# A change to a kernel

A Trainium2 kernel in Tile for eight cores. Each change is traced through the code before it is run; then its result is given, and at the end why.

## The inputs

From the reference program:

~~~python
D_MODEL = 2048
BATCH = 1
SEQ = 256
DEPTH = 2
CHUNK = 64
Q_BLOCK = 128
SB_HEADS = 8
SB_HEAD_DIM = 128
SB_WIDTH = SB_HEADS * SB_HEAD_DIM
MLA_HEADS = 8
MLA_NOPE = 128
MLA_ROPE = 64
MLA_V = 128
MLA_Q_LORA = 768
MLA_KV_LORA = 512
ROPE_THETA = 10000.0
D_FF = 5632
CONV_WIDTH = 3
EPS = 1e-6
IN_SPLITS = [SB_WIDTH, SB_WIDTH, SB_WIDTH, MLA_Q_LORA, MLA_KV_LORA, MLA_ROPE, D_MODEL, D_MODEL]
IN_COLS = int(sum(IN_SPLITS))
kernel_name = "hybrid_stickbreak_mla_convffn"
_drawn_inputs = setup_float32
def setup_float32(seed: int = 0) -> dict:
    key = jax.random.key(0)
    ks = jax.random.split(key, 20)
    f32 = jnp.float32
    def w(k, shape, fan_in):
        return jax.random.normal(k, shape, f32) * (fan_in ** -0.5)
    def gain(k, shape):
        return 1.0 + 0.02 * jax.random.normal(k, shape, f32)
    return {
        "x": jax.random.normal(ks[0], (BATCH, SEQ, D_MODEL), f32),
        "norm1_g": gain(ks[1], (DEPTH, D_MODEL)),
        "w_in": w(ks[2], (DEPTH, D_MODEL, IN_COLS), D_MODEL),
        "b_gate": 0.02 * jax.random.normal(ks[3], (DEPTH, 2 * D_MODEL), f32),
        "q_norm_g": gain(ks[4], (DEPTH, MLA_Q_LORA)),
        "w_uq": w(ks[5], (DEPTH, MLA_Q_LORA, MLA_HEADS * (MLA_NOPE + MLA_ROPE)), MLA_Q_LORA),
        "kv_norm_g": gain(ks[6], (DEPTH, MLA_KV_LORA)),
        "w_ukv": w(ks[7], (DEPTH, MLA_KV_LORA, MLA_HEADS * (MLA_NOPE + MLA_V)), MLA_KV_LORA),
        "w_proj_sb": w(ks[8], (DEPTH, SB_WIDTH, D_MODEL), SB_WIDTH),
        "w_proj_mla": w(ks[9], (DEPTH, MLA_HEADS * MLA_V, D_MODEL), MLA_HEADS * MLA_V),
        "w_out": w(ks[10], (DEPTH, D_MODEL, D_MODEL), D_MODEL),
        "norm2_g": gain(ks[11], (DEPTH, D_MODEL)),
        "w_up": w(ks[12], (DEPTH, D_MODEL, 2 * D_FF), D_MODEL),
        "conv_w": w(ks[13], (DEPTH, CONV_WIDTH, 2 * D_FF), CONV_WIDTH),
        "conv_b": 0.02 * jax.random.normal(ks[14], (DEPTH, 2 * D_FF), f32),
        "w_down": w(ks[15], (DEPTH, D_FF, D_MODEL), D_FF),
        "final_g": gain(ks[16], (D_MODEL,)),
    }
def setup_float32(seed=0):
    import zlib
    import numpy as np
    out = dict(_drawn_inputs(seed))
    spreads = {}
    factors = {'norm1_g': 4.087,
     'b_gate': 8.0,
     'q_norm_g': 8.0,
     'kv_norm_g': 8.0,
     'norm2_g': 2.808,
     'conv_b': 2.821,
     'final_g': 2.899}
    for name, (base, spread) in spreads.items():
        noise = np.random.default_rng([zlib.crc32(name.encode()), seed]).standard_normal(out[name].shape)
        drawn = base * np.exp(spread * noise) if base else spread * noise
        out[name] = __import__('jax').numpy.asarray(drawn.astype(out[name].dtype))
    for name, factor in factors.items():
        out[name] = (out[name] * factor).astype(out[name].dtype)
    return out
def setup_inputs():
    return {k: jnp.asarray(v).astype(jnp.bfloat16) for k, v in setup_float32(0).items()}
~~~

## The kernel

This version passes the check below. Parts that the changes do not touch are left out, as marked.

~~~python
import numpy as np
import concourse.bass as bass
from concourse import mybir
BF = mybir.dt.bfloat16
F16 = mybir.dt.float16
F32 = mybir.dt.float32
U16 = mybir.dt.uint16
ACTF = mybir.ActivationFunctionType
ALU = mybir.AluOpType
AX = mybir.AxisListType
D = 2048
SEQ = 256
T = 128
NT = 16
FF = 704
EPS = 1e-6
# ... lines 17 to 31 left out
def rope_table():
    c = np.zeros((64, 512), np.float32)
    inv = 1.0 / (10000.0 ** (np.arange(0, 64, 2, dtype=np.float32) / 64))
    ang = np.arange(SEQ, dtype=np.float32)[:, None] * inv[None, :].astype(np.float32)
    cos, sin = np.cos(ang).T, np.sin(ang).T
    c[0:32, 0:256] = cos
    c[32:64, 0:256] = cos
# ... lines 39 to 44 stand in the diff
        self.deps, self.outs, self.level, self.done, self.start = set(), [], 0.0, None, None
def cost(t):
    if t.eng == "SP":
        return t.dma + 2.2
# ... lines 49 to 64 left out
BANKS = {"at": 2, "mm": 2, "ff": 3}
# ... lines 66 to 120 left out
def plan(tasks, res, cap, early=None, filler=None):
# ... lines 122 to 140 left out
    while len(order) < len(tasks) + fills or ev:
# ... lines 142 to 195 left out
        now, _, kind, t = heapq.heappop(ev)
# ... lines 197 to 211 left out
def kernel(tc, ins, outs):
    nc = tc.nc
    out = outs[0]
    V, A, PE = nc.vector, nc.scalar, nc.tensor
    pid = nc.sync.partition_id()
# ... lines 217 to 222 stand in the diff
        cst = es.enter_context(tc.sbuf_pool(name="cst", bufs=1))
        wp = es.enter_context(tc.sbuf_pool(name="wp", bufs=1))
        ex = es.enter_context(tc.sbuf_pool(name="ex", bufs=1))
        sb = es.enter_context(tc.sbuf_pool(name="sb", bufs=2))
        ps = es.enter_context(tc.psum_pool(name="ps", bufs=1))
        res, cap, tasks, group = {}, {}, [], ["in0"]
        def mk(pool, shape, dt, name, tag, bufs):
            assert name not in res, name
            res[name] = tag
            cap[tag] = BANKS.get(tag, bufs)
            return pool.tile(list(shape), dt, name=name, tag=tag, bufs=bufs)
# ... lines 234 to 239 left out
        def task(eng, dur, fn, r="", w="", dma=0.0, at=0.0):
            tasks.append(Task(len(tasks), eng, dur, fn, r.split(), w.split(), dma, at, group[0]))
# ... lines 242 to 256 left out
        def load(dst, src, key, us):
            j, sum_ = len(sizes) - 1, 0.0
            while j >= 0 and sum_ < depth[0]:
                sum_ += sizes[j]
                j -= 1
            behind = j if j >= 0 else None
            r = f"ld{j}" if j >= 0 else ""
            key += f" ld{len(sizes)}"
            sizes.append(us)
            task("SP", 0.06, lambda: dma_load(dst, src, behind), r, key, dma=us)
        def w4(shape, name, dt=BF):
            return mk(wp, shape, dt, name, "w4", W4)
        xtok = []
        for h in range(2):
            xt = mk(wp, [128, D], BF, f"xtok{h}", "w4", W4)
            load(xt[:], x_in[0, h * T:(h + 1) * T, :], f"xtok{h}", 1.46)
            xtok.append(xt)
        grow = cst.tile([16, 128], BF, name="grow")
        nc.scalar.dma_start(out=grow[:], in_=ins["norm1_g"][0].rearrange("(r c) -> r c", c=128))
        prow = cst.tile([128, 128], BF, name="prow")
# ... lines 277 to 291 stand in the diff
            ld(prow[18:22, :], ins["norm2_g"].rearrange("l (r c) -> (l r) c", c=128))
            ld(prow[22:26, :], ins["b_gate"][:, bass.ds(p2 * 256, 256)].rearrange("l (r c) -> l r c", c=128))
            ld(prow[26:30, :], ins["b_gate"][:, bass.ds(p2 * 256 + D, 256)].rearrange("l (r c) -> l r c", c=128))
            ld(prow[34:36, :], ins["final_g"].rearrange("(r c) -> r c", c=128))
            for which in range(2):
                base = p2 * FF + which * 5632
                main, rest = base + 64, base
                ld(prow[36 + which * 30:66 + which * 30, :],
                   ins["conv_w"][:, :, bass.ds(main, 640)].rearrange("l t (r c) -> (l t) r c", c=128))
                ld(prow[96 + which * 10:106 + which * 10, :],
                   ins["conv_b"][:, bass.ds(main, 640)].rearrange("l (r c) -> l r c", c=128))
                ld(prow[116:122, which * 64:which * 64 + 64],
                   ins["conv_w"][:, :, bass.ds(rest, 64)].rearrange("l t c -> (l t) c"))
                ld(prow[122:124, which * 64:which * 64 + 64], ins["conv_b"][:, bass.ds(rest, 64)])
        W = {}
        def load_win_c(l):
            w = ins["w_in"][l].rearrange("(t p) c -> p t c", p=128)
            for i in range(2):
                t = w4([128, 8, 256], f"m{i}_{l}")
                load(t[:], w[:, 8 * i:8 * i + 8, bass.ds(pid * 256 + OFF[3], 256)], f"m{i}_{l}", 1.56)
                W["m", i, l] = t
        def load_win_qkv(l):
            w = ins["w_in"][l].rearrange("(t p) c -> p t c", p=128)
# ... lines 315 to 324 left out
        def load_gates(l):
            w = ins["w_in"][l].rearrange("(t p) c -> p t c", p=128)
            for g in range(2):
                for kh in range(2):
                    t = w4([128, 8, 256], f"g{g}{kh}_{l}")
                    load(t[:], w[:, kh * 8:kh * 8 + 8, bass.ds(pid * 256 + OFF[6 + g], 256)], f"g{g}{kh}_{l}", 1.56)
                    W["g", g, kh, l] = t
        def load_mid(l):
            for n in ("w_proj_sb", "w_proj_mla"):
                t = w4([128, 8, 256], f"{n}_{l}")
                load(t[:], ins[n][l].rearrange("(t p) c -> p t c", p=128), f"{n}_{l}", 1.56)
                W[n, l] = t
            for kh in range(2):
                t = w4([128, 8, 256], f"wo{kh}_{l}")
                load(t[:], ins["w_out"][l].rearrange("(t p) c -> p t c", p=128)[:, kh * 8:kh * 8 + 8], f"wo{kh}_{l}", 1.56)
                W["out", kh, l] = t
        def load_up(l):
            w = ins["w_up"][l].rearrange("(t p) c -> p t c", p=128)
            for k in range(8):
                t = mk(wp, [128, 2, 2 * FF], BF, f"up{k}_{l}", "wu", 8)
                load(t[:, :, 640:704], w[:, 2 * k:2 * k + 2, bass.ds(pid * FF, 64)], f"up{k}_{l}:r", 0.2)
                load(t[:, :, 0:640], w[:, 2 * k:2 * k + 2, bass.ds(pid * FF + 64, 640)], f"up{k}_{l}:g", 0.95)
                load(t[:, :, 704:1408], w[:, 2 * k:2 * k + 2, bass.ds(pid * FF + 5632, 704)], f"up{k}_{l}:v", 1.05)
                W["up", k, l] = t
        def load_down(l):
            w = ins["w_down"][l].rearrange("(r x) c -> x r c", r=8)
            for k in range(6):
                if k < 5:
                    t = w4([128, 8, 256], f"dn{k}_{l}")
# ... lines 354 to 360 stand in the diff
        G.memset(identt[:], 0.0)
        G.affine_select(out=identt[:], in_=identt[:], compare_op=ALU.not_equal, fill=1.0, base=0,
                        pattern=[[-1, 128]], channel_multiplier=1)
# ... lines 364 to 370 stand in the diff
        V.tensor_copy(identb[:], identf)
        ident16 = cst.tile([128, 128], F16, name="ident16")
        V.tensor_copy(ident16[:], identf)
        negtri = cst.tile([128, 128], F16, name="negtri")
        G.memset(negtri[:], -1.0)
        G.affine_select(out=negtri[:], in_=negtri[:], compare_op=ALU.is_ge, fill=0.0, base=0,
                        pattern=[[-1, 128]], channel_multiplier=1)
        maskb = cst.tile([128, 128], BF, name="maskb")
        G.memset(maskb[:], 0.0)
        G.affine_select(out=maskb[:], in_=maskb[:], compare_op=ALU.is_gt, fill=NEG, base=0,
                        pattern=[[1, 128]], channel_multiplier=-1)
        chab = cst.tile([1, 256], BF, name="chab")
# ... lines 383 to 385 left out
        negone = cst.tile([128, 128], F16, name="negone")
        V.memset(negone[:], -1.0)
        onesf = cst.tile([128, 128], F32, name="onesf")
        V.memset(onesf[:], 1.0)
        cosT = rope[:, 0:256]
        sinT = rope[:, 256:512]
        g0 = cst.tile([128, 16], F32, name="g0")
# ... lines 393 to 410 stand in the diff
        for h in range(2):
            both[h] = ex.tile([128, 8 * C0 + 16 * T], F16, name=f"ev{h}")
            evc[h] = both[h][:, 0:8 * C0].rearrange("p (r c) -> p r c", r=8)
# ... lines 414 to 416 left out
            eva[h] = both[h][:, 0:48 * T].rearrange("p (r q t) -> p r q t", r=8, q=6)
            evx[h] = ex.tile([128, 8, 2 * T + 2], F16, name=f"evx{h}")
        pay_c = [cst.tile([128, C0], F16, name=f"payc{h}") for h in range(2)]
# ... lines 420 to 422 left out
        cc = es.enter_context(tc.collective(replica_groups=GROUPS, shared_outs=shared, sems=24 + 4 * len(SENDS)))
        sem_i = [0]
        def send(dst, src, pattern, key, rd, us, kind="repeat"):
# ... lines 426 to 429 left out
            task("POOL", 0.1, lambda: inc.append(
                cc.remote_dma_broadcast_einops(dst.bitcast(U16), src.bitcast(U16), remote_sem=s, **{kind: pattern})),
                rd, x, dma=us)
            task("POOL", 0.0, lambda: cc.wait_inc(s, inc[0], acquire=[dst]), x, key)
        MM = 0.066
        def bcast(ap, n, k):
# ... lines 436 to 445 stand in the diff
        def row_bcast(cols, name):
            k = len(cols)
            dg = mk(sb, [128, 2, 2, T], F16, "dg_" + name, "s1", 4)
            for i, (c, cn) in enumerate(cols):
                task("DVE", 0.2, lambda i=i, c=c: V.tensor_scalar(dg[:, 0, i], identf, c, None, ALU.mult), cn, f"dg_{name}:h{i}")
                task("DVE", 0.26, lambda i=i, c=c: V.scalar_tensor_tensor(dg[:, 1, i], identf, c, dg[:, 0, i], ALU.mult, ALU.subtract),
                     f"{cn} dg_{name}:h{i}", f"dg_{name}:l{i}")
            p = bank([128, 2, T], F32, "bp_" + name, "at", 2)
            def f():
                for x in range(2):
                    PE.matmul(p[:, 0:k], onesh[:], dg[:, x, 0:k], start=x == 0, stop=x == 1)
            task("PE", 2 * MM * k, f, " ".join(f"dg_{name}:{x}{i}" for i in range(k) for x in "hl"), "bp_" + name)
            r = mk(sb, [128, k, T], F32, name, f"rb{k}", 4 if k == 1 else 2)
            task("ACT", a_t(128 * k), lambda: A.copy(r[:], p[:, 0:k]), "bp_" + name, name)
            return r
        def mms(p, wx, n=None, first=True, last=True):
            for i, (a, b) in enumerate(wx):
                PE.matmul(p, a, b, start=first and i == 0, stop=last and i == len(wx) - 1, skip_group_check=True)
        rcol, rbc, hi, S = {}, {}, {}, {}
        def stage_in(h):
            xt = xtok[h]
            ss = small(f"ss0{h}", "ssc", 2)
            hi[h] = mk(sb, [128, NT, T], F16, f"hi{h}", "HL", 2)
            for b in range(4):
                p = bank([128, 4, T], BF, f"xtp{h}{b}", "at", 2)
                def tr(b=b, p=p):
                    for i in range(4):
                        t = b * 4 + i
                        PE.transpose(p[:, i], xt[:, t * 128:(t + 1) * 128], identb[:])
                task("PE", 0.43, tr, f"xtok{h}", f"xtp{h}{b}")
                xg = mk(sb, [128, 4, T], F32, f"xg{h}{b}", "cv", 2)
                g = g0[:, b * 4:b * 4 + 4].unsqueeze(2).broadcast_to([128, 4, T])
                task("DVE", 0.6, lambda p=p, g=g, xg=xg: V.tensor_tensor(xg[:], p[:], g, ALU.mult), f"xtp{h}{b}", f"xg{h}{b}")
                task("ACT", 0.5, lambda b=b, xg=xg: A.copy(hi[h][:, b * 4:b * 4 + 4], xg[:]), f"xg{h}{b}", f"hi{h}:{b}")
                task("DVE", 0.6, lambda b=b, xg=xg: V.tensor_tensor(
# ... lines 481 to 488 stand in the diff
            def tr():
                for j in range(2):
                    PE.transpose(p[:, j], xown[:, h, j * 128:(j + 1) * 128], identb[:])
            task("PE", 0.14, tr, "params", f"xop{h}")
            task("ACT", a_t(256), lambda: A.copy(xres[:, :, h * T:(h + 1) * T], p[:]), f"xop{h}", f"xres{h}")
# ... lines 494 to 500 left out
        def st_c(l, h):
            n = f"c{l}{h}"
            p = bank([128, 2, T], F32, "p" + n, "mm", 3)
            for b in range(4):
                for slot in range(2):
                    w = W["m", b // 2, l][:, :, 128 * slot:128 * slot + 128]
                    for part in range(2 - l):
                        def f(slot=slot, w=w, b=b, part=part):
                            mms(p[:, slot], [(w[:, t % 8], lo[h][:, t] if part else hT(l, h, t)) for t in range(4 * b, 4 * b + 4)],
                                first=slot == 0 and b == 0 and part == 0, last=b == 3 and part == 1 - l)
                        one = b == 0 and part == 0
                        task("PE", 4 * MM, f, f"m{b // 2}_{l}" + (f" evx{h}" if l else f" lo{h}:{b}" if part else f" hi{h}:{b}")
                             + (f" p{n}:first" if one and slot else ""), f"p{n}:{slot}" + (f" p{n}:first" if one and not slot else ""))
            rb, rn = rbc[h], rname[h][1]
            t1 = mk(sb, [128, 2, T], F32, "t1" + n, "s1", 4)
# ... lines 516 to 522 stand in the diff
                task("ACT", 0.3, lambda i=i, g=g, hi_=hi_: A.activation(pay[:, hi_], t1[:, i], ACTF.Identity, scale=g),
                     f"t1{n} par1", f"pc{h}:h{i}")
                if l == 0:
                    task("DVE", 0.26, lambda i=i, g=g, hi_=hi_, lo_=lo_: V.scalar_tensor_tensor(
                        pay[:, lo_], t1[:, i], g, pay[:, hi_], ALU.mult, ALU.subtract), f"t1{n} pc{h}:h{i}", f"pc{h}:l{i}")
            sp = bank([128, 2], F32, "sp" + n, "at", 2)
            def fst():
                for i in range(2):
                    PE.matmul(sp[:, i:i + 1], sq[:, i], onesf[:, 0:1], start=True, stop=True)
            task("PE", 0.14, fst, f"sq{n}", "sp" + n)
            cw = C0 if l == 0 else C1
            task("DVE", 0.08, lambda: V.tensor_copy(pay[:, cw - 4:cw].bitcast(F32), sp), "sp" + n, f"pc{h}:s")
            send(evc[h][:, :, 0:cw], pay[:, 0:cw], "R p f -> S p R f", f"evc{h}",
                 f"pc{h}:h0 pc{h}:h1 pc{h}:s" + (f" pc{h}:l0 pc{h}:l1" if l == 0 else ""), 2.95 if l == 0 else 1.47)
        def st_kr(l, h):
# ... lines 538 to 543 left out
            if l == 0:
                k0 = mk(sb, [64, T], F32, "k0" + n, "s05", 5)
                task("DVE", 0.2, lambda: V.tensor_tensor(k0[:], ev[0:64, 5, 0:T], ev[0:64, 5, 2 * T:3 * T], ALU.add), f"evc{h}", "k0" + n)
                k, kk = k0[:], "k0" + n
            else:
# ... lines 549 to 557 stand in the diff
            p = bank([128, 2, T], F32, "pqk" + n, "mm", 3)
            pv = bank([128, T], F32, "pv" + n, "mm", 3)
            for i in range(3):
                w = W["qkv", i, l]
                def f(i=i, w=w):
                    pairs = [(w[:, t], hT(l, h, t)) for t in range(NT)]
                    if i < 2:
                        mms(p[:, i], pairs)
                    else:
                        mms(pv, [(b, a) for a, b in pairs])
                task("PE", 16 * MM, f, f"qkv{i}_{l} " + hkey(l, h), f"pqk{n}:{i}" if i < 2 else f"pv{n}")
            if h == 0:
                S["kT", l] = mk(sb, [128, SEQ], F16, f"kT{l}", "kT", 1)
                S["v", l] = mk(sb, [128, 2, T], F16, f"v{l}", "v", 1)
            q = mk(sb, [128, T], F16, "qT" + n, "qT", 2)
            S["qT", l, h] = q
            rb, (rcn, rn) = rbc[h], rname[h]
            rc = rcol[h]
            task("DVE", 0.26, lambda: V.scalar_tensor_tensor(q[:], p[:, 0], float(128 ** -0.5), rb[:, 0], ALU.mult, ALU.mult),
                 f"pqk{n}:0 {rn}", "qT" + n)
            task("DVE", 0.2, lambda: V.tensor_tensor(S["kT", l][:, h * T:h * T + T], p[:, 1], rb[:, 0], ALU.mult),
                 f"pqk{n}:1 {rn}", f"kT{l}:{h}")
            task("DVE", 0.2, lambda: V.tensor_scalar(S["v", l][:, h], pv, rc[:], None, ALU.mult),
                 f"pv{n} {rcn}", f"v{l}:{h}")
        def st_sb(l, h):
# ... lines 583 to 585 left out
            kk = " ".join(f"kT{l}:{b}" for b in range(nb))
            vk = " ".join(f"v{l}:{b}" for b in range(nb))
            z = bank([128, 2, T], F32, "z" + n, "at", 2)
            def f():
                for kb in range(nb):
                    PE.matmul(z[:, kb], kT[:, kb * T:kb * T + T], q[:], start=kb == 0, stop=True, skip_group_check=True)
                PE.matmul(z[:, h], identb[:], maskb[:], start=False, stop=True, skip_group_check=True)
# ... lines 593 to 601 left out
            task("DVE", d_t(128 * nb), lambda: V.scalar_tensor_tensor(sp[:, 0:nb], z[:, 0:nb], 0.0, az[:, 0:nb], ALU.max, ALU.add),
                 f"z{n} az{n}:1", "spl" + n)
# ... lines 604 to 616 left out
            task("DVE", 0.2, lambda: V.tensor_copy(pay[:], o[:]), "osb" + n, "pays" + n)
            send(evs[h][:], pay[:], "R p f -> S p R f", f"evs{h}", "pays" + n, 0.73)
        def st_gate(l, h):
            n = f"{l}{h}"
            pg = [bank([128, 2, T], F32, f"pg{n}{g}", "mm", 3) for g in range(2)]
            for g in range(2):
                for j in range(2):
                    task("PE", 16 * MM, lambda g=g, j=j: mms(
                        pg[g][:, j], [(W["g", g, t // 8, l][:, t % 8, j * 128:j * 128 + 128], hT(l, h, t)) for t in range(NT)]),
                        f"g{g}0_{l} g{g}1_{l} " + hkey(l, h), f"pg{n}{g}:{j}")
            y = mk(sb, [128, 4, T], F32, "gy" + n, "cv", 2)
            rb, rn = rbc[h], rname[h][1]
            e = mk(sb, [128, 4, T], F32, "gate" + n, "gate", 2)
            for g in range(2):
                c = slice(2 * g, 2 * g + 2)
                task("DVE", 0.34, lambda c=c, g=g: V.tensor_tensor(y[:, c], pg[g], bcast(rb[:, 0], 128, 2), ALU.mult),
                     f"pg{n}{g}:0 pg{n}{g}:1 {rn}", f"gy{n}:{g}")
                for j in range(2):
                    cc_ = g * 4 + l * 2 + j
                    task("ACT", 0.3, lambda g=g, j=j, cc_=cc_: A.activation(
                        e[:, g * 2 + j], y[:, g * 2 + j], ACTF.Exp, scale=-1.0, bias=nbg[:, cc_:cc_ + 1]),
                        f"gy{n}:{g} par", f"gate{n}:{g}{j}")
                task("DVE", 0.3, lambda c=c: V.tensor_scalar(e[:, c], e[:, c], 1.0, 1e19, ALU.add, ALU.min),
                     f"gate{n}:{g}0 gate{n}:{g}1", f"gate{n}:{g}a")
                task("ACT", 0.3, lambda c=c: A.activation(e[:, c], e[:, c], ACTF.Ln), f"gate{n}:{g}a", f"gate{n}:{g}b")
                task("ACT", 0.3, lambda c=c: A.activation(e[:, c], e[:, c], ACTF.Exp, scale=-1.0), f"gate{n}:{g}b", f"gate{n}:{g}")
            S["gate", l, h] = e
        def st_u(l, h):
            n = f"{l}{h}"
            ev = evc[h]
            cw = C0 if l == 0 else C1
            st = small("stu" + n, "stc2", 2, 2)
# ... lines 649 to 656 stand in the diff
            uk, kk = f"uq_{l} evc{h}", f"ukv_{l} evc{h}"
            p = bank([128, 2, T], F32, f"pu{n}q", "mm", 3)
            pk = bank([128, 2, T], F32, f"pu{n}k", "mm", 3)
            col = lambda r, s, x: ev[:, r, (2 * x + s) * T:(2 * x + s + 1) * T]
# ... lines 661 to 663 left out
            task("PE", 4 * MM * (2 - l), lambda: mms(pk[:, 0], [(ukv[:, i, 0:128], col(r, s, x)) for i, (r, s) in enumerate(kvs)
                                                               for x in range(2 - l)]), kk, f"pu{n}k:0")
            task("PE", 6 * MM * (2 - l), fq(0, 0, 128), uk, f"pu{n}q:0")
            task("PE", 6 * MM * (2 - l), fq(1, 128, 64), uk, f"pu{n}q:1")
            task("PE", 4 * MM, lambda: mms(pk[:, 1], [(col(r, s, 0), ukv[:, i, 128:256]) for i, (r, s) in enumerate(kvs)]), kk, f"pu{n}k:1")
            if h == 0:
                S["kn", l] = mk(sb, [128, SEQ], F32, f"kn{l}", "kn", 1)
                S["vm", l] = mk(sb, [128, 2, T], F16, f"vm{l}", "vm", 1)
            c = slice(h * T, h * T + T)
            qn = mk(sb, [128, T], F32, "qn" + n, "qn", 2)
            qs = mk(sb, [64, T], F32, "qs" + n, "s05", 5)
            qa = mk(sb, [64, T], F32, "qa" + n, "s05", 5)
            qb = mk(sb, [64, T], F32, "qb" + n, "s05", 5)
            qr = mk(sb, [64, T], F32, "qr" + n, "qr", 2)
# ... lines 678 to 686 stand in the diff
            S["qn", l, h], S["qr", l, h] = qn, qr
        def st_mla(l, h):
            n = f"{l}{h}"
            nb = h + 1
            nk = nb * T
            sc = 192 ** -0.5
            s = bank([128, 256], F32, "sm" + n, "at", 2)
# ... lines 694 to 696 left out
            task("PE", 0.27 * nb, lambda: PE.matmul(s[:, 0:nk], S["qn", l, h][:], S["kn", l][:, 0:nk], start=True, stop=False,
                                                   skip_group_check=True), f"qn{n} {knk}", f"sm{n}:0")
            def f():
                PE.matmul(s[:, h * T:nk], chab[:, 0:128], chab[:, 128:256], start=False, stop=False, skip_group_check=True)
                PE.matmul(s[:, 0:nk], S["qr", l, h][:], S["kr", l][:, 0:nk], start=False, stop=True, skip_group_check=True)
            task("PE", 0.27 * nb + 0.1, f, f"qr{n} {krk} sm{n}:0", f"sm{n}:1")
            m, nm, ls, rl = (small(k + n, k, 2) for k in ("mx", "nm", "ls", "rl"))
            task("DVE", d_t(nk), lambda: V.tensor_reduce(m[:], s[:, 0:nk], AX.X, ALU.max), f"sm{n}:1", "mx" + n)
            task("DVE", 0.08, lambda: V.tensor_scalar(nm[:], m[:], -sc, None, ALU.mult), "mx" + n, "nm" + n)
            pr = mk(sb, [128, 256], F16, "pr" + n, "pr", 2)
            task("ACT", a_t(nk) + 0.05, lambda: A.activation(pr[:, 0:nk], s[:, 0:nk], ACTF.Exp, bias=nm[:], scale=sc, accum_out=ls[:]),
                 f"sm{n}:1 nm{n}", f"pr{n}:0 ls{n}")
            task("DVE", 0.08, lambda: V.reciprocal(rl[:], ls[:]), "ls" + n, "rl" + n)
            task("DVE", 0.2, lambda: V.tensor_scalar(pr[:, 0:nk], pr[:, 0:nk], rl[:], None, ALU.mult), f"pr{n}:0 rl{n}", f"pr{n}:1")
# ... lines 711 to 716 left out
            task("DVE", d_t(nk), lambda: V.tensor_copy(pT[:, 0:nb], pt[:, 0:nb]), "pt" + n, "pT" + n)
            o = bank([128, T], F32, "om" + n, "at", 2)
            def f2():
                for kb in range(nb):
                    PE.matmul(o[:], S["vm", l][:, kb], pT[:, kb], start=kb == 0, stop=kb == h)
            task("PE", 0.066 * nb, f2, f"pT{n} {vmk}", "om" + n)
            pay = mk(sb, [128, T], F16, "paym" + n, "paym", 1)
            task("DVE", 0.2, lambda: V.tensor_copy(pay[:], o[:]), "om" + n, "paym" + n)
            send(evm[h][:], pay[:], "R p f -> S p R f", f"evm{h}", "paym" + n, 0.73)
        def st_proj(l, h):
# ... lines 727 to 730 left out
            for ev, ek, nm, dst, dk, gi in ((evs, "evs", "w_proj_sb", tm, "tm", 0), (evm, "evm", "w_proj_mla", tn, "tn", 1)):
                p = bank([128, 2, T], F32, f"pp{gi}{n}", "mm", 3)
                for j in range(2):
                    task("PE", 8 * MM, lambda j=j, ev=ev, nm=nm, p=p: mms(
                        p[:, j], [(W[nm, l][:, r, j * 128:j * 128 + 128], ev[h][:, r]) for r in range(8)]),
                        f"{ek}{h} {nm}_{l}", f"pp{gi}{n}:{j}")
                task("DVE", 0.34, lambda dst=dst, p=p, gi=gi: V.tensor_tensor(dst[:], p[:], g[:, 2 * gi:2 * gi + 2], ALU.mult),
                     f"pp{gi}{n}:0 pp{gi}{n}:1 gate{n}:{gi}", dk + n)
            pay = mk(sb, [128, 2, T], F16, "payq" + n, "payq", 2)
            task("DVE", 0.34, lambda: V.tensor_tensor(pay[:], tm[:], tn[:], ALU.add), f"tm{n} tn{n}", "payq" + n)
            send(evq[h], pay[:], "R p j f -> S p R j f", f"evc{h}", "payq" + n, 1.46)
        def x_update(l, h, p, pk, gcol, n):
            xr = xres[:, :, h * T:h * T + T]
# ... lines 744 to 750 stand in the diff
            sp = bank([128, 2], F32, "sx" + n, "at", 2)
            def f():
                for j in range(2):
                    PE.matmul(sp[:, 0:1], sq[:, j], onesf[:, 0:1], start=j == 0, stop=j == 1)
            task("PE", 0.4, f, "sqx" + n, "sx" + n)
            task("ACT", 0.1, lambda: A.copy(pay[:, 2 * T:2 * T + 2].bitcast(F32), sp[:, 0:1]), "sx" + n, f"payx{n}:s")
            send(evx[h][:], pay[:], "R p f -> S p R f", f"evx{h}", f"payx{n}:x payx{n}:s", 1.47)
        def st_out(l, h):
            n = f"o{l}{h}"
            p = bank([128, 2, T], F32, "p" + n, "mm", 3)
            for j in range(2):
                task("PE", 16 * MM, lambda j=j: mms(
                    p[:, j], [(W["out", t // 8, l][:, t % 8, j * 128:j * 128 + 128], evq[h][:, t // 2, t % 2]) for t in range(NT)]),
                    f"evc{h} wo0_{l} wo1_{l}", f"p{n}:{j}")
            x_update(l, h, p, f"p{n}:0 p{n}:1", 18 + 2 * l, n)
        def x_rstd(h, n, bc=True):
# ... lines 767 to 773 stand in the diff
        CHUNKS = [((0, 0), (2, 0), (0, 1), (2, 1)), ((0, 2), (2, 2), (0, 3), (2, 3)), ((0, 4), (2, 4), (1, 0))]
        def st_up(l, h):
            n = f"{l}{h}"
            x_rstd(h, "f" + n)
            rb, rn = rbc[h], rname[h][1]
            if h == 0:
                S["u", l] = mk(sb, [128, 11, SEQ + 2], F16, f"u{l}", "HL", 2)
# ... lines 781 to 787 stand in the diff
                nn = len(chunk)
                bn = f"{n}{b}"
                if b == 0 and h in KOUT[l]:
                    outer = [bank([128, 4, T], F32, f"pup{n}{x}", "ff", 3) for x in range(3)]
                    for k in range(8):
                        for x in range(3):
                            def f(k=k, x=x):
                                for t in (2 * k, 2 * k + 1):
                                    for i, (kind, m) in enumerate(CHUNKS[x]):
                                        c0 = (0, 640, 768)[kind] + m * 128
                                        PE.matmul(outer[x][:, i], W["up", k, l][:, t % 2, c0:c0 + 128],
                                                  evx[h][:, k, (t % 2) * T:(t % 2) * T + T],
                                                  start=t == 0 and i == 0, stop=t == NT - 1, skip_group_check=True)
                            task("PE", 2 * len(CHUNKS[x]) * MM, f, f"up{k}_{l}:g up{k}_{l}:r up{k}_{l}:v evx{h}",
                                 " ".join(f"pup{n}{x}:{i}" for i in range(len(CHUNKS[x]))))
                if h in KOUT[l]:
                    two = [(outer[b][:, i0:i0 + 2], f"pup{bn}") for i0 in (0, 2)]
                else:
                    two = [(bank([128, 2, T], F32, f"pup{bn}{i0}", "ff", 3), f"pup{bn}{i0}") for i0 in range(0, nn, 2)]
                    for i, (kind, m) in enumerate(chunk):
                        p, pn = two[i // 2]
                        c0 = (0, 640, 768)[kind] + m * 128
                        wk = " ".join(f"up{k}_{l}:{x}" for k in range(8) for x in (("g",), ("r", "v"), ("v",))[kind])
# ... lines 811 to 813 left out
                for i0 in range(0, nn, 2):
                    k = min(2, nn - i0)
                    q = 2 * b + i0 // 2
                    p, pn = two[i0 // 2]
                    qn = f"{n}{q}"
                    cv = mk(sb, [128, 2, T], F32, "cw" + qn, "cw", 3)
                    task("DVE", d_t(128 * k), lambda p=p, i0=i0, k=k, b=b: V.tensor_tensor(
                        u[:, 4 * b + i0:4 * b + i0 + k, 2 + o:2 + o + T], p[:, 0:k], bcast(rb[:, 0], 128, k), ALU.mult),
                        " ".join(f"{pn}:{i}" for i in range(i0, i0 + k)) + f" {rn}", f"u{l}:{q}{h}")
                    uk = f"u{l}:{q}{h} " + (f"u{l}:{q}0" if h else f"u{l}:z")
                    for i in range(k):
# ... lines 825 to 833 left out
                        task("ACT", 0.39, lambda i=i, uu=uu, col=col, cv=cv: A.activation(
                            cv[:, i], uu[:, o + 2:o + 2 + T], ACTF.Identity, scale=col(2), bias=col(3)), f"u{l}:{q}{h} par", f"cw{qn}:{i}")
                        task("DVE", 0.26, lambda i=i, uu=uu, col=col, cv=cv: V.scalar_tensor_tensor(
                            cv[:, i], uu[:, o + 1:o + 1 + T], col(1), cv[:, i], ALU.mult, ALU.add), f"cw{qn}:{i} {uk}", f"cw{qn}:{i}")
                        task("DVE", 0.26, lambda i=i, uu=uu, col=col, cv=cv: V.scalar_tensor_tensor(
                            cv[:, i], uu[:, o:o + T], col(0), cv[:, i], ALU.mult, ALU.add), f"cw{qn}:{i} {uk}", f"cw{qn}:{i}")
                    en = "fe" + qn
                    e = mk(sb, [128, T], F32, en, "fe", 3)
                    rows = slice(0, 128) if k == 2 else slice(0, 64)
                    task("ACT", 0.2, lambda e=e, cv=cv, rows=rows: A.activation(e[rows], cv[rows, 0], ACTF.Exp, scale=-1.0), f"cw{qn}:0", en)
                    task("DVE", 0.14, lambda e=e, rows=rows: V.tensor_scalar(e[rows], e[rows], 1.0, 1e19, ALU.add, ALU.min), en, en)
                    task("ACT", 0.2, lambda e=e, rows=rows: A.activation(e[rows], e[rows], ACTF.Ln), en, en)
                    task("ACT", 0.2, lambda e=e, rows=rows: A.activation(e[rows], e[rows], ACTF.Exp, scale=-1.0), en, en)
                    if k == 2:
                        task("DVE", 0.2, lambda e=e, cv=cv: V.tensor_tensor(e[:], cv[:, 0], e[:], ALU.mult), f"{en} cw{qn}:0", en)
                        task("DVE", 0.2, lambda e=e, cv=cv, q=q: V.tensor_tensor(act[:, q], e[:], cv[:, 1], ALU.mult),
                             f"{en} cw{qn}:1", f"act{n}:{q}")
# ... lines 851 to 858 stand in the diff
        def st_down(l, h):
            n = f"d{l}{h}"
            p = bank([128, 2, T], F32, "p" + n, "ff", 3)
            flat = p.rearrange("p j t -> p (j t)")
            if l == 1:
                def f():
                    for j in range(2):
# ... lines 866 to 883 stand in the diff
            n = f"r{l}{h}"
            p, pn = S["down", l, h], f"pd{l}{h}:54"
            if l == 0:
                x_update(l, h, p, pn, 16, n)
                return
# ... lines 889 to 895 stand in the diff
            send(evx[h][:], pay[:], "R p f -> S p R f", f"evx{h}", f"payx{n}:x payx{n}:s", 1.47)
        def st_final(h):
            x_rstd(h, f"z{h}", bc=False)
            rc, rcn = rcol[h], rname[h][0]
            ob = mk(wp, [128, D], BF, f"ob{h}", "w4", W4)
            for i in range(4):
                o = ob[:, 512 * i:512 * i + 512].rearrange("p (r f) -> p r f", r=2)
                e = evx[h][:, 2 * i:2 * i + 2, 0:2 * T]
                if i % 2:
                    task("ACT", 0.5, lambda o=o, e=e: A.activation(o, e, ACTF.Identity, scale=rc[:]), f"{rcn} evx{h}", f"ob{h}:{i}")
                else:
                    task("DVE", 0.5, lambda o=o, e=e: V.tensor_scalar(o, e, rc[:], None, ALU.mult), f"{rcn} evx{h}", f"ob{h}:{i}")
                task("SP", 0.06, lambda i=i: nc.sync.dma_start(
# ... lines 909 to 915 stand in the diff
                depth[0] = d
                f(l)
        for h in range(2):
            group[0] = f"in{h}"
            stage_in(h)
# ... lines 921 to 927 stand in the diff
        pps = bank([128, 128], BF, "pps", "at", 2)
        task("PE", 0.1, lambda: PE.transpose(pps[:], prow[:], identb[:]), "params", "pps")
        def fpar():
            V.tensor_copy(par[:], pps[:])
            V.tensor_scalar(nbg[:], par[:, 22:30], -1.0, None, ALU.mult)
# ... lines 933 to 937 left out
        for j in range(2):
            task("DVE", 0.2, lambda j=j: V.tensor_scalar(gd[:, j], identf, par[:, 34 + j:35 + j], None, ALU.mult), "par", f"gd:{j}")
        gp = bank([128, 2, T], F32, "gfps", "at", 2)
        task("PE", 0.53, lambda: PE.matmul(gp[:], onesf[:], gd[:], start=True, stop=True), "gd:0 gd:1", "gfps")
        task("ACT", 0.3, lambda: A.copy(gfin[:], gp[:]), "gfps", "gfin")
        for l in range(2):
            for h in range(2):
                for name, st in (("a", lambda l, h: l and x_rstd(h, f"a{l}{h}")), ("c", st_c), ("qkv", st_qkv), ("sb", st_sb), ("u", st_u), ("kr", st_kr),
# ... lines 946 to 948 left out
                    st(l, h)
# ... lines 950 to 961 left out
~~~

## The check

Each version is built for the chip and then run in the instruction-level simulator with its race detector on. The run must end, and the outputs must be finite and agree with the reference within bounds. A version can fail by a data race, a semaphore race, a deadlock, NaN or inf, wrong values, a read of memory that it has not written, or a refusal by the build. The simulator fills memory that was never written with NaN and refuses most reads of bytes that still belong to an earlier tile. Tile gives a tile its slot at its first write; tiles of one tag take their slots in the order in which the code first writes them, while other ready work may be reordered; a deadlock over slots is found when the kernel is built.

## Change 1, to the kernel above

~~~diff
--- before.py
+++ after.py
@@ -39,6 +39,11 @@
     c[0:32, 256:512] = sin
     c[32:64, 256:512] = -sin
     return c
+def rank_table():
+    c = np.zeros((128, 8, 4), np.float32)
+    for r in range(8):
+        c[:, r, 0:3] = 1 - r % 2, r % 2, (768 if r < 3 else 512) ** -0.5
+    return c.reshape(128, 32)
 class Task:
     def __init__(self, i, eng, dur, fn, r, w, dma, at, g):
         self.i, self.eng, self.dur, self.fn, self.r, self.w, self.dma, self.at, self.g = i, eng, dur, fn, r, w, dma, at, g
@@ -217,6 +222,7 @@
     A.preload_act_table_set("natural_log_exp_and_others")
     x_in = ins["x"]
     table = nc.inline_tensor(rope_table(), "ropetab")
+    ranks = nc.inline_tensor(rank_table(), "ranktab")
     import contextlib
     es = contextlib.ExitStack()
     with es:
@@ -277,15 +283,19 @@
         V.memset(prow[:], 0.0)
         prow1 = cst.tile([32, 128], BF, name="prow1")
         V.memset(prow1[:], 1.0)
+        apid = A.partition_id()
+        mine = cst.tile([128, 4], F32, name="mine")
+        nc.scalar.dma_start(out=mine[:], in_=ranks[:, bass.ds(apid * 4, 4)])
+        even, odd, croot = mine[:, 0:1], mine[:, 1:2], mine[:, 2:3]
+        for l in range(2):
+            nc.scalar.dma_start(out=prow1[16 * l:16 * l + 6, :], in_=ins["q_norm_g"][l].rearrange("(r c) -> r c", c=128))
+            nc.scalar.dma_start(out=prow1[16 * l + 6:16 * l + 10, :], in_=ins["kv_norm_g"][l].rearrange("(r c) -> r c", c=128))
         rope = cst.tile([64, 512], F32, name="rope")
         xown = cst.tile([128, 2, 256], BF, name="xown")
         def load_params():
             G = nc.gpsimd
             p2 = G.partition_id()
             ld = lambda d, s: G.dma_start(out=d, in_=s)
-            for l in range(2):
-                ld(prow1[16 * l:16 * l + 6, :], ins["q_norm_g"][l].rearrange("(r c) -> r c", c=128))
-                ld(prow1[16 * l + 6:16 * l + 10, :], ins["kv_norm_g"][l].rearrange("(r c) -> r c", c=128))
             ld(rope[:], table[:, :])
             ld(xown[:], x_in[0].rearrange("(h p) c -> p h c", p=128)[:, :, bass.ds(p2 * 256, 256)])
             ld(prow[16:18, :], ins["norm1_g"][1, bass.ds(p2 * 256, 256)].rearrange("(r c) -> r c", c=128))
@@ -354,7 +364,8 @@
                     load(t[:], w[64 + 128 * k:192 + 128 * k], f"dn{k}_{l}", 1.56)
                 else:
                     t = dn5
-                    load(t[64:128], w[0:64], f"dn{k}_{l}", 0.8)
+                    for r in range(2):
+                        load(t[64 * r:64 * r + 64], w[0:64].rearrange("x (a b) c -> x b a c", b=2)[:, r], f"dn{k}_{l}:{r}", 0.4)
                 W["dn", k, l] = t
         G = nc.gpsimd
         identt = cst.tile([128, 128], F32, name="identf")
@@ -364,7 +375,7 @@
         lo = [w4([128, NT, T], f"lo{h}", F16) for h in range(2)]
         for h in range(2):
             task("DVE", 0.1, lambda h=h: V.memset(lo[h][:, 0, 0:2], 0.0), "", f"lo{h}")
-        dn5 = cst.tile([128, 8, 256], BF, name="dn5")
+        dn5 = cst.tile([128, 4, 256], BF, name="dn5")
         load_params()
         identf = identt[:]
         identb = cst.tile([128, 128], BF, name="identb")
@@ -393,18 +404,10 @@
         gps = ps.tile([128, 16], BF, name="gps0", tag="at", bufs=2)
         PE.transpose(gps[:], grow[:], identb[0:16, 0:16])
         A.copy(g0[:], gps[:])
-        epst = cst.tile([128, 6], F32, name="epst")
-        epsb, rootb = {}, {}
-        for i, n in enumerate((D, 768, 512)):
-            V.memset(epst[:, i:i + 1], float(n * EPS))
-            epsb[n] = epst[:, i:i + 1]
-            V.memset(epst[:, 3 + i:4 + i], float(0.5 * np.log(n)))
-            rootb[n] = epst[:, 3 + i:4 + i]
         par = cst.tile([128, 128], F32, name="par")
         par1 = cst.tile([128, 4], F32, name="par1")
         nbg = cst.tile([128, 8], F32, name="nbg")
         gfin = cst.tile([128, 2, T], F32, name="gfin")
-        G.memset(dn5[0:64], 0.0)
         xres = cst.tile([128, 2, SEQ], F32, name="xres")
         C0, C1 = 4 * T + 4, 2 * T + 4
         evc, evs, evm, evq, evx, eva, both = {}, {}, {}, {}, {}, {}, {}
@@ -436,10 +439,9 @@
             return ap.unsqueeze(1).broadcast_to([n, k, T])
         def small(name, tag, bufs, n=1):
             return mk(sb, [128, n], F32, name, tag, bufs)
-        def rstd_from(ss, n, name, rd):
+        def rstd_from(ms, name, rd):
             r = small(name, "rcol", 10)
-            task("ACT", 0.22, lambda: A.activation(r[:], ss, ACTF.Ln, bias=epsb[n]), rd, name + ":l")
-            task("ACT", 0.22, lambda: A.activation(r[:], r[:], ACTF.Exp, scale=-0.5, bias=rootb[n]), name + ":l", name)
+            task("POOL", 0.12, lambda: G.tensor_scalar(r[:], ms, EPS, -0.5, ALU.add, ALU.pow), rd, name)
             return r
         onesh = cst.tile([128, 128], F16, name="onesh")
         V.memset(onesh[:], 1.0)
@@ -481,8 +483,8 @@
                     lo[h][:, b * 4:b * 4 + 4], xg[:], hi[h][:, b * 4:b * 4 + 4], ALU.subtract),
                     f"xg{h}{b} hi{h}:{b} lo{h}", f"lo{h}:{b}")
             jk = mk(wp, [128, D], F16, f"jk{h}", "w4", W4)
-            task("ACT", 1.8, lambda: A.activation(jk[:], xt[:], ACTF.Square, accum_out=ss[:]), f"xtok{h}", f"ss0{h} jk{h}")
-            rcol[h] = rstd_from(ss[:], D, f"rc0{h}", f"ss0{h}")
+            task("ACT", 1.8, lambda: A.activation(jk[:], xt[:], ACTF.Square, scale=D ** -0.5, accum_out=ss[:]), f"xtok{h}", f"ss0{h} jk{h}")
+            rcol[h] = rstd_from(ss[:], f"rc0{h}", f"ss0{h}")
             rbc[h] = row_bcast([(rcol[h][:], f"rc0{h}")], f"rbc0{h}")
         def stage_own(h):
             p = bank([128, 2, T], BF, f"xop{h}", "at", 2)
@@ -516,7 +518,7 @@
             task("DVE", 0.34, lambda: V.tensor_tensor(t1[:], p, bcast(rb[:, 0], 128, 2), ALU.mult), f"p{n}:0 p{n}:1 {rn}", "t1" + n)
             pay = pay_c[h]
             sq = mk(sb, [128, 2, T], F32, "sq" + n, "s1", 4)
-            task("ACT", 0.31, lambda: A.activation(sq[:], t1[:], ACTF.Square), "t1" + n, "sq" + n)
+            task("ACT", 0.31, lambda: A.activation(sq[:], t1[:], ACTF.Square, scale=croot), "t1" + n, "sq" + n)
             for i in range(2):
                 g = par1[:, 2 * l + i:2 * l + i + 1]
                 hi_, lo_ = slice(i * T, i * T + T), slice((2 + i) * T, (3 + i) * T)
@@ -549,9 +551,9 @@
                 k, kk = ev[0:64, 5, 0:T], f"evc{h}"
             ka = mk(sb, [64, T], F32, "ka" + n, "s05", 5)
             kb = mk(sb, [64, T], F32, "kb" + n, "s05", 5)
-            task("DVE", 0.2, lambda: V.tensor_tensor(ka[:], k, cosT[:, c], ALU.mult), f"{kk} params1", "ka" + n)
-            task("DVE", 0.2, lambda: V.tensor_tensor(kb[0:32], k[32:64], sinT[32:64, c], ALU.mult), f"{kk} params1", f"kb{n}:0")
-            task("DVE", 0.2, lambda: V.tensor_tensor(kb[32:64], k[0:32], sinT[0:32, c], ALU.mult), f"{kk} params1", f"kb{n}:1")
+            task("DVE", 0.2, lambda: V.tensor_tensor(ka[:], k, cosT[:, c], ALU.mult), f"{kk} rope", "ka" + n)
+            task("DVE", 0.2, lambda: V.tensor_tensor(kb[0:32], k[32:64], sinT[32:64, c], ALU.mult), f"{kk} rope", f"kb{n}:0")
+            task("DVE", 0.2, lambda: V.tensor_tensor(kb[32:64], k[0:32], sinT[0:32, c], ALU.mult), f"{kk} rope", f"kb{n}:1")
             task("DVE", 0.2, lambda: V.tensor_tensor(kr[:, c], ka[:], kb[:], ALU.add), f"ka{n} kb{n}:0 kb{n}:1", f"kr{l}:{h}")
         def st_qkv(l, h):
             n = f"{l}{h}"
@@ -649,8 +651,8 @@
             for i, (r0, r1) in enumerate(((0, 3), (3, 5))):
                 task("DVE", 0.08, lambda i=i, r0=r0, r1=r1: V.tensor_reduce(
                     st[:, i:i + 1], ev[:, r0:r1, cw - 4:cw].bitcast(F32), AX.XY, ALU.add), f"evc{h}", f"stu{n}:{i}")
-            rq = rstd_from(st[:, 0:1], 768, "rq" + n, f"stu{n}:0")
-            rk = rstd_from(st[:, 1:2], 512, "rk" + n, f"stu{n}:1")
+            rq = rstd_from(st[:, 0:1], "rq" + n, f"stu{n}:0")
+            rk = rstd_from(st[:, 1:2], "rk" + n, f"stu{n}:1")
             rb = row_bcast([(rq[:], "rq" + n), (rk[:], "rk" + n)], "rqk" + n)
             rbn = "rqk" + n
             uq, ukv = W["uq", l], W["ukv", l]
@@ -678,9 +680,9 @@
             task("DVE", 0.2, lambda: V.tensor_tensor(S["kn", l][:, c], pk[:, 0], rb[:, 1], ALU.mult), f"pu{n}k:0 {rbn}", f"kn{l}:{h}")
             task("DVE", 0.2, lambda: V.tensor_tensor(qn[:], p[:, 0], rb[:, 0], ALU.mult), f"pu{n}q:0 {rbn}", "qn" + n)
             task("DVE", 0.2, lambda: V.tensor_tensor(qs[:], p[0:64, 1], rb[0:64, 0], ALU.mult), f"pu{n}q:1 {rbn}", "qs" + n)
-            task("DVE", 0.2, lambda: V.tensor_tensor(qa[:], qs[:], cosT[:, c], ALU.mult), f"qs{n} params1", "qa" + n)
-            task("DVE", 0.2, lambda: V.tensor_tensor(qb[0:32], qs[32:64], sinT[32:64, c], ALU.mult), f"qs{n} params1", f"qb{n}:0")
-            task("DVE", 0.2, lambda: V.tensor_tensor(qb[32:64], qs[0:32], sinT[0:32, c], ALU.mult), f"qs{n} params1", f"qb{n}:1")
+            task("DVE", 0.2, lambda: V.tensor_tensor(qa[:], qs[:], cosT[:, c], ALU.mult), f"qs{n} rope", "qa" + n)
+            task("DVE", 0.2, lambda: V.tensor_tensor(qb[0:32], qs[32:64], sinT[32:64, c], ALU.mult), f"qs{n} rope", f"qb{n}:0")
+            task("DVE", 0.2, lambda: V.tensor_tensor(qb[32:64], qs[0:32], sinT[0:32, c], ALU.mult), f"qs{n} rope", f"qb{n}:1")
             task("DVE", 0.2, lambda: V.tensor_tensor(qr[:], qa[:], qb[:], ALU.add), f"qa{n} qb{n}:0 qb{n}:1", "qr" + n)
             task("DVE", 0.2, lambda: V.tensor_scalar(S["vm", l][:, h], pk[:, 1], rk[:], None, ALU.mult),
                  f"pu{n}k:1 rk{n}", f"vm{l}:{h}")
@@ -744,7 +746,7 @@
             task("DVE", 0.34, lambda: V.tensor_tensor(xr, p[:, 0:2], xr, ALU.add), f"{pk} xres{h}", f"xres{h}")
             pay = mk(sb, [128, 2 * T + 2], F16, "payx" + n, "payx", 2)
             sq = mk(sb, [128, 2, T], F32, "sqx" + n, "s1", 4)
-            task("ACT", 0.31, lambda: A.activation(sq[:], xr, ACTF.Square), f"xres{h}", "sqx" + n)
+            task("ACT", 0.31, lambda: A.activation(sq[:], xr, ACTF.Square, scale=D ** -0.5), f"xres{h}", "sqx" + n)
             task("DVE", 0.34, lambda: V.tensor_tensor(
                 pay[:, 0:2 * T].rearrange("p (j t) -> p j t", j=2), xr,
                 par[:, gcol:gcol + 2].unsqueeze(2).broadcast_to([128, 2, T]), ALU.mult), f"xres{h} par", f"payx{n}:x")
@@ -767,7 +769,7 @@
             st = small("xst" + n, "xst", 2)
             task("DVE", 0.1, lambda: V.tensor_reduce(
                 st[:], evx[h][:, :, 2 * T:2 * T + 2].bitcast(F32).rearrange("p r s -> p s r"), AX.X, ALU.add), f"evx{h}", "xst" + n)
-            rcol[h] = rstd_from(st[:], D, "rcx" + n, "xst" + n)
+            rcol[h] = rstd_from(st[:], "rcx" + n, "xst" + n)
             if bc:
                 rbc[h] = row_bcast([(rcol[h][:], "rcx" + n)], "rbx" + n)
             rname[h] = ("rcx" + n, "rbx" + n)
@@ -781,7 +783,6 @@
                 task("DVE", 0.1, lambda: V.memset(S["u", l][:, :, 0:2], 0.0), f"xstf{n}", f"u{l}:z")
             u = S["u", l]
             act = mk(sb, [128, 6, T], F16, "act" + n, "act", 2)
-            task("DVE", 0.1, lambda: V.memset(act[0:64, 5], 0.0), f"xstf{n}", f"act{n}:z")
             S["act", l, h] = act
             o = h * T
             for b, chunk in enumerate(CHUNKS):
@@ -851,8 +852,10 @@
                     else:
                         sg = mk(sb, [128, T], F32, "sg" + n, "sg", 1)
                         task("DVE", 0.2, lambda e=e, cv=cv: V.tensor_tensor(sg[64:128], cv[0:64, 0], e[0:64], ALU.mult), f"{en} cw{qn}:0", f"sg{n}")
-                        task("DVE", 0.2, lambda cv=cv: V.tensor_tensor(act[64:128, 5], sg[64:128], cv[64:128, 0], ALU.mult),
-                             f"sg{n} cw{qn}:0", f"act{n}:5")
+                        for r0, side in ((0, even), (64, odd)):
+                            task("DVE", 0.2, lambda cv=cv, r0=r0, side=side: V.scalar_tensor_tensor(
+                                act[r0:r0 + 64, 5], sg[64:128], side[64:128], cv[64:128, 0], ALU.mult, ALU.mult),
+                                f"sg{n} cw{qn}:0", f"act{n}:5" if r0 else f"act{n}:z")
             for i, (q0, q1) in enumerate(SENDS):
                 send(eva[h][:, :, q0:q1], act[:, q0:q1], "R p j f -> S p R j f", f"eva{h}:{i}",
                      " ".join(f"act{n}:{q}" for q in range(q0, q1)) + (f" act{n}:z" if q1 == 6 else ""), 0.73 * (q1 - q0))
@@ -866,18 +869,30 @@
                         PE.matmul(p[:, j], xres[:, j, h * T:h * T + T], identf, start=j == 0, stop=False, skip_group_check=True)
                 task("PE", 0.54, f, f"xres{h} act{l}{h}:4", f"p{n}:x")
             for i, (q0, q1) in enumerate(SENDS):
-                for q in range(q0, q1):
+                if q1 == 6:
+                    mg = mk(sb, [128, 4, T], F16, "mg" + n, "mg", 2)
+                    two = eva[h].rearrange("p (a b) q t -> p a b q t", b=2)
+                    task("DVE", 0.4, lambda: V.tensor_tensor(mg[:], two[:, :, 0, 5], two[:, :, 1, 5], ALU.add), f"eva{h}:{i}", "mg" + n)
+                    def f():
+                        for r in range(4):
+                            w, a = dn5[:, r], mg[:, r]
+                            if l == 1:
+                                PE.matmul(flat, a, w, start=False, stop=r == 3, skip_group_check=True)
+                            else:
+                                for j in range(2):
+                                    PE.matmul(p[:, j], w[:, j * 128:j * 128 + 128], a, start=False, stop=r == 3, skip_group_check=True)
+                    task("PE", 8 * MM, f, f"mg{n} dn5_{l}:0 dn5_{l}:1 p{n}:x", f"p{n}:54")
+                for q in range(q0, min(q1, 5)):
                     for r0 in (0, 4):
                         def f(q=q, r0=r0):
                             for r in range(r0, r0 + 4):
                                 w, a = W["dn", q, l][:, r], eva[h][:, r, q]
-                                last = q == 5 and r == 7
                                 if l == 1:
-                                    PE.matmul(flat, a, w, start=False, stop=last, skip_group_check=True)
+                                    PE.matmul(flat, a, w, start=False, stop=False, skip_group_check=True)
                                 else:
                                     for j in range(2):
                                         PE.matmul(p[:, j], w[:, j * 128:j * 128 + 128], a, start=q == 0 and r == 0 and j == 0,
-                                                  stop=last, skip_group_check=True)
+                                                  stop=False, skip_group_check=True)
                         task("PE", 8 * MM, f, f"eva{h}:{i} dn{q}_{l}" + (f" p{n}:x" if l or q or r0 else ""), f"p{n}:{q}{r0}" + (f" p{n}:x" if q == r0 == l == 0 else ""))
             S["down", l, h] = p
         def st_red(l, h):
@@ -889,7 +904,7 @@
             pay = mk(sb, [128, 2 * T + 2], F16, "payx" + n, "payx", 2)
             sq = mk(sb, [128, 2, T], F32, "sqx" + n, "s1", 4)
             st = small("stf" + n, "xst", 2)
-            task("ACT", 0.4, lambda: A.activation(sq[:], p, ACTF.Square, accum_out=st[:]), pn, f"sqx{n} stf{n}")
+            task("ACT", 0.4, lambda: A.activation(sq[:], p, ACTF.Square, scale=D ** -0.5, accum_out=st[:]), pn, f"sqx{n} stf{n}")
             task("DVE", 0.34, lambda: V.tensor_tensor(
                 pay[:, 0:2 * T].rearrange("p (j t) -> p j t", j=2), p, gfin[:], ALU.mult), f"{pn} gfin", f"payx{n}:x")
             task("ACT", 0.1, lambda: A.copy(pay[:, 2 * T:2 * T + 2].bitcast(F32), st[:]), "stf" + n, f"payx{n}:s")
@@ -909,7 +924,8 @@
                     out=out[0, h * T:(h + 1) * T, 512 * i:512 * i + 512], in_=ob[:, 512 * i:512 * i + 512]), f"ob{h}:{i}", dma=0.4)
         def gates_done(l, h):
             return S["gate", l, h]
-        task("NONE", 0.0, lambda: None, "", "params1", at=10.5)
+        task("NONE", 0.0, lambda: None, "", "params1", at=4.5)
+        task("NONE", 0.0, lambda: None, "", "rope", at=10.5)
         task("NONE", 0.0, lambda: None, "", "params", at=24.5)
         for l in range(2):
             for d, f in zip(DEPTH[l], (load_win_c, load_u, load_win_qkv, load_gates, load_mid, load_up, load_down)):
@@ -921,7 +937,6 @@
             rname[h] = (f"rc0{h}", f"rbc0{h}")
         pp1 = bank([128, 32], BF, "pp1", "at", 2)
         task("PE", 0.1, lambda: PE.transpose(pp1, prow1[:], identb[0:32, 0:32]), "params1", "pp1")
-        apid = A.partition_id()
         task("ACT", 0.1, lambda: A.copy(par1[:].rearrange("p (l i) -> p l i", l=2), pp1.rearrange(
             "p (l a) -> p l a", l=2)[:, :, bass.ds(apid * 2, 2)]), "pp1", "par1")
         group[0] = "own"
~~~

### Trace

1. The diff in order.
- `rank_table` makes [128, 8, 4] float32; `ranks` holds it in DRAM.
- `apid` moves up; `mine` [128, 4] is loaded on the ACT queue; the `prow1` gain loads move from POOL to ACT.
- `dn5` shrinks from [128, 8, 256] to [128, 4, 256] and is filled by two loads.
- `epst`, `epsb`, `rootb` and `G.memset(dn5[0:64], 0.0)` go.
- `rstd_from` becomes one POOL `tensor_scalar` (add, pow).
- The `Square` tasks take scales: `D ** -0.5`, or `croot` in `st_c`.
- Rope readers wait on key `rope`; `params1` moves to 4.5.
- The memset of `act[0:64, 5]` becomes a masked product.
- `st_down` adds `mg` (tag `mg`, 2 slots) and four-slice matmuls for q 5; q 0 to 4 keep the old loop.

2. Is `mine` right on each rank? Row r holds `1 - r % 2, r % 2`, then the root, then 0, and `bass.ds(apid * 4, 4)` selects it. Rank 0 gets 1, 0, 768^-0.5; rank 4 gets 1, 0, 512^-0.5; rank 7 gets 0, 1, 512^-0.5. All 128 partitions are alike. The load is traced before every reader, so Tile orders them. Closed.

3. `prow1`: `V.memset(prow1[:], 1.0)` is traced before the ACT-queue loads, so Tile waits between them. Rows 0 to 9 and 16 to 25 receive gains; the others stay 1.0, as ranks 5 to 7 expect. The reader is the `pp1` transpose, which depends on the tile and not on the planning time 4.5. `apid` is an ACT value, used in ACT instructions only. Closed.

4. Do the scales match the new statistic? Before: (ss + n·EPS)^-0.5 · n^0.5. Now ms = ss/n, then (ms + EPS)^-0.5, which is equal.
- `stage_in` squares `D ** -0.5 * x` and sums: ss/2048.
- `st_c` uses `croot`. `st_u` sums ranks 0 to 2 (768 = 3·256) and ranks 3 to 4 (512 = 2·256), each divided by its own n.
- `x_update` and the final `st_red` use `D ** -0.5`, summed over eight ranks in `x_rstd`.
Every printed caller of `rstd_from` has a scaled producer.

5. Is the POOL instruction legal? Its input `ms` is a `small` or `st` slice, and its output is `small`; both are float32 in `sb`, which is SBUF. The Trainium skill page "GPSIMD Engine Reference" forbids PSUM only, and none is touched. On pow for this engine the Trainium skill does not say; the base is at least EPS, so the result is finite. Each partition's input is written by ACT or DVE, so the hazard between Q7 cores does not arise. `G` is set in `kernel` before `stage_in` runs.

6. Can POOL jam, since `cc.wait_inc` also sits there? The rstd task is placed by `plan` after its producers, and the order has no rank-dependent branch in the printed lines. A rstd behind a wait needs only other cores' earlier sends in the same order, so no cycle forms.

7. `dn5` contents. `w` is [704, 8, 256] and `w[0:64]` is [64, 8, 256]. The split `(a b)` with b = 2, then `[:, r]`, gives [64, 4, 256], the shape of `t[64 * r:64 * r + 64]`. Partitions 0 to 63, slice a hold rank 2a's rows 0 to 63; partitions 64 to 127 hold rank 2a + 1's. Both halves are written, so the lost memset leaves no unwritten byte.

8. `act[:, 5]`. `sg[64:128]`, `side[64:128]` and `cv[64:128, 0]` all start at partition 64, so the Trainium skill's hang clause on two SBUF inputs in different quadrants ("VectorE: DVE Perf Modes") does not apply. Outputs go to 0:64 and 64:128. Rank 2: first half takes the product times 1, second times 0. Rank 3 is reversed. Both halves are written, under `act{n}:z` and `act{n}:5`, and the send with `q1 == 6` reads both keys.

9. `mg`: `two[:, :, 0, 5]` and `two[:, :, 1, 5]` are [128, 4, T] SBUF float16 at the same partition. Slice a, 0:64 = rank 2a + 0; 64:128 = 0 + rank 2a + 1. The sum is exact. Matmul r = 0 pairs ranks 0 and 1 with `dn5[:, 0]`; r = 3 pairs 6 and 7. This equals the old eight half-empty contractions. Four names share two slots. Space: `dn5` frees 2048 bytes, `mg` takes 2·1024; no growth.

10. Is the accumulation opened first? For l = 0 the start is at q = 0, r = 0, j = 0, which writes `p{n}:x`; `mg` reads `p{n}:x`. For l = 1 the identity task opens it. The key holds.

11. Is the consumer after all partial sums? `st_red` waits on `p{n}:54`, which the `mg` task now writes, while any q tasks of the same send would be appended after it with keys that nothing printed reads. Could `x_update` be emitted before, say, `:44`? The old `:54` task likewise lacked `:40`, `:44` and `:50` as inputs; that settles nothing, because `plan` is left out. By timing, with a last send of (4, 6): the q 4 tasks are ready at arrival, 0.53 each, while `mg` first needs a DVE add of 0.4 plus the hand-over. `:40` starts at once; at 0.53 either `:44` or `mg` goes; if `mg`, `:44` starts when `mg` ends, and the DVE reader also needs that end. Emission before the reader is likely; Tile then makes the read wait for every earlier-emitted matmul. With a last send of (5, 6), q 0 to 4 arrive earlier still. It stays a residual risk resting on left-out lines.

12. The early `stop=True` before later matmuls: the Trainium skill page "PSUM — Partial Sum Buffer" says `last_mm` has no effect, and bits stay set until the next `first_mm`, so later matmuls still add. `skip_group_check=True` is set.

13. The layer 1 load into `dn5` overwrites layer 0's weights; is it traced after the layer 0 reads? It follows the layer 1 `w4` and `wu` loads on SP, the `wu` ones needing layer 0's up tiles released. The remainder depends on `plan`; the two new reads come at the same place as the old ones. Residual only.

14. Rope readers wait on `rope` at 10.5, the old time of `params1`; data order comes from the tile itself.

15. No printed line leads to a certain fault. The riskiest new access is the read of `p` through `p{n}:54`, closed by the DVE step in front of the `mg` matmuls, which leaves the q 4 tasks ready earlier. The version is expected to pass; failing that, wrong values come first.

Verdict before the run: it passes the check (chance of passing: 80 in 100).

### Result

The version was refused by the build.

~~~text
AssertionError: tensor_scalar on nc.gpsimd: op0=add and op1=pow must each be one of bypass, add, subtract, mult, max, min, is_equal, is_gt, is_ge, is_le, is_lt, the Pool engine's TENSOR_SCALAR op set (neuron-cc: NCC_IXCG966 "Instruction engine check failed (Pool)"; a bit-vector op pair is a Vector-engine-only form there, NCC_IBIR766). not_equal and the bit-vector ops run on nc.vector.tensor_scalar; divide, pow, mod and abs_max on neither engine's tensor_scalar
~~~

## Trying a fix

The build stops at a `tensor_scalar` on `nc.gpsimd` with op0=add and op1=pow. The only printed line with that pair is the one that change 1 put into `rstd_from`: `G.tensor_scalar(r[:], ms, EPS, -0.5, ALU.add, ALU.pow)`. Add is in the Pool engine's set and pow is not. The message adds that pow runs on neither engine's `tensor_scalar`, so a move to `nc.vector` would be refused too. Step 5 of the trace passed this instruction on memory and finiteness alone. A repair has to supply (ms + EPS)^-0.5 without pow in a `tensor_scalar`: here a `Ln` with bias EPS, then an `Exp` with scale -0.5, both on ACT. The scaled means stay, so one EPS serves every width and no root bias returns. The bias needs a [128, 1] operand; the fourth column of `mine` is unused, and `rank_table` can hold EPS there. No other printed line uses pow.

~~~diff
--- before.py
+++ after.py
@@ -43,5 +43,5 @@
     c = np.zeros((128, 8, 4), np.float32)
     for r in range(8):
-        c[:, r, 0:3] = 1 - r % 2, r % 2, (768 if r < 3 else 512) ** -0.5
+        c[:, r] = 1 - r % 2, r % 2, (768 if r < 3 else 512) ** -0.5, EPS
     return c.reshape(128, 32)
 class Task:
@@ -287,5 +287,5 @@
         mine = cst.tile([128, 4], F32, name="mine")
         nc.scalar.dma_start(out=mine[:], in_=ranks[:, bass.ds(apid * 4, 4)])
-        even, odd, croot = mine[:, 0:1], mine[:, 1:2], mine[:, 2:3]
+        even, odd, croot, epsb = mine[:, 0:1], mine[:, 1:2], mine[:, 2:3], mine[:, 3:4]
         for l in range(2):
             nc.scalar.dma_start(out=prow1[16 * l:16 * l + 6, :], in_=ins["q_norm_g"][l].rearrange("(r c) -> r c", c=128))
@@ -442,5 +442,6 @@
         def rstd_from(ms, name, rd):
             r = small(name, "rcol", 10)
-            task("POOL", 0.12, lambda: G.tensor_scalar(r[:], ms, EPS, -0.5, ALU.add, ALU.pow), rd, name)
+            task("ACT", 0.22, lambda: A.activation(r[:], ms, ACTF.Ln, bias=epsb), rd, name + ":l")
+            task("ACT", 0.22, lambda: A.activation(r[:], r[:], ACTF.Exp, scale=-0.5), name + ":l", name)
             return r
         onesh = cst.tile([128, 128], F16, name="onesh")
~~~

`Ln` and `Exp` with a pointer bias are the forms that passed before change 1, and exp(-0.5 · ln(ms + EPS)) is the value wanted. No tile is added, since EPS fills an unused column of `mine`. The refusal hid the rest of the change. The main risk there is the order on `p{n}:54`: its reader names none of the q 0 to 4 matmul tasks, and left-out lines decide whether they come first. Chance of passing: 70 in 100.

The patched version passed the check.

The run confirms that the build accepts `Ln` and `Exp` with EPS from `mine` and that the values agree; it was not run on a chip. The patch cures the fault for the check. It gives up the change's move of this root to POOL; the scaled means and the single EPS stay. A separate [128, 1] tile set to EPS could have held the bias instead. The text before the run said that the bias needs a [128, 1] operand; that is too strict, since the instruction also takes an immediate bias, and the patch only keeps to the pointer form that the kernel already used for `Ln`. The doubt about `p{n}:54` rests on left-out lines; this run passed with those lines as they were.

## Why change 1 failed

The deciding rule is the build's own: each op of a Pool `tensor_scalar` must be in that engine's set. It comes from the message. Before the change, `rstd_from` was two ACT activations, `Ln` and then `Exp`, so the root never reached a `tensor_scalar`. The operands, float32 columns in SBUF, play no part.

On a chip. The build refuses this version, so no program exists and nothing reaches a chip.

The trace in hindsight. Step 5 went wrong. It asked "Is the POOL instruction legal?", noted "the base is at least EPS, so the result is finite", and then treated the operation as legal. Finiteness answers a question about values; whether the engine offers the op was left open and then dropped. Step 15 repeated the gap by naming the read of `p` through `p{n}:54` as the riskiest access.

The printed code gave a warning: the passing kernel computed the same root as two ACT activations, and none of its printed `tensor_scalar` calls uses pow. `ALU.pow` first appears in this diff, on an engine that had no `tensor_scalar` in the printed lines. That made it the least supported instruction of the change, though the kernel does not print the op set.

Step 11's doubt about `p{n}:54` did not decide the case: the patched version leaves those lines alone and passed. Steps 2, 4, 7, 8 and 9 recount correctly. Step 6 reached a harmless conclusion from a false premise: the printed `cc.wait_inc(s, inc[0], acquire=[dst])` only declares that the semaphore will gain a count, so by default it executes nothing and holds no engine. This core's later reads and writes of `dst` wait for that count; the declaration by itself would not have held back an rstd on POOL that does not touch `dst`.

To carry over. When a change gives an instruction an ALU op that it has not used on that engine before, whether or not the arithmetic also moves there, check that engine's op set for that instruction, op by op; legal memory and a finite result do not show that the op exists.
